# A change to a kernel

A Trainium2 kernel in raw Bass. Each change is traced through the code before it is run; then its result is given, and at the end why.

## The inputs

From the reference program:

~~~python
D_MODEL = 1024
BATCH = 1
SEQ = 256
DEPTH = 2
DEC_BATCH = 8
DEC_SEQ = 4
PAST_LEN = 2048
PAGE_SIZE = 128
N_MIXERS = 2
N_GLA_LAYERS = (DEPTH + 1) // 2
N_MLSTM_LAYERS = DEPTH // 2
N_DENSE_LAYERS = (DEPTH + 1) // 2
N_MOE_LAYERS = DEPTH // 2
QK_W = D_MODEL // 2
V_W = D_MODEL
GLA_HEADS = 4
GLA_DK = QK_W // GLA_HEADS
GLA_DV = V_W // GLA_HEADS
GLA_RANK = 16
GLA_TAU = 16.0
GLA_IN = 2 * QK_W + 2 * V_W + GLA_RANK
MLSTM_HEADS = 8
MLSTM_DK = QK_W // MLSTM_HEADS
MLSTM_DV = V_W // MLSTM_HEADS
GATE_CAP = 15.0
FORGET_BIAS = 3.0
MLSTM_IN = 2 * QK_W + 2 * V_W + 2 * MLSTM_HEADS
CHUNK = 64
D_FF = 2816
N_EXPERTS = 8
TOP_K = 2
D_FF_EXPERT = 3584
EPS = 1e-6
F32 = jnp.float32
kernel_name = 'gla_mlstm_hybrid_moe_decode_step'
~~~

The reference program's inputs, by name, type and shape:

~~~text
x_prompt: float32 [1, 256, 1024]
x_sample: float32 [8, 4, 1024]
state_gla_S: float32 [1, 8, 4, 128, 256]
state_mlstm_C: float32 [1, 8, 8, 64, 128]
state_mlstm_n: float32 [1, 8, 8, 64]
state_mlstm_m: float32 [1, 8, 8]
norm_mix: float32 [2, 1024]
norm_ffn: float32 [2, 1024]
norm_final: float32 [1024]
gla_w_in: float32 [1, 1024, 3088]
gla_w_a2: float32 [1, 16, 512]
gla_b_a: float32 [1, 512]
gla_g_norm: float32 [1, 4, 256]
gla_w_out: float32 [1, 1024, 1024]
mlstm_w_in: float32 [1, 1024, 3088]
mlstm_b_gate: float32 [1, 16]
mlstm_g_norm: float32 [1, 8, 128]
mlstm_w_out: float32 [1, 1024, 1024]
ffn_w_gu: float32 [1, 1024, 5632]
ffn_w_down: float32 [1, 2816, 1024]
moe_w_router: float32 [1, 1024, 8]
moe_b_router: float32 [1, 8]
moe_w_gu: float32 [1, 8, 1024, 7168]
moe_w_down: float32 [1, 8, 3584, 1024]
~~~

## The kernel

This version passes the check below. Parts that the changes do not touch are left out, as marked.

~~~python
from contextlib import ExitStack
import concourse.bass as bass
from concourse import mybir
F32 = mybir.dt.float32
F32R = mybir.dt.float32r
I32 = mybir.dt.int32
U32 = mybir.dt.uint32
ALU = mybir.AluOpType
ACT = mybir.ActivationFunctionType
AX_X = mybir.AxisListType.X
P = 128
D = 1024
KT = D // P
NP_, NB, NS = 256, 8, 4
NSM = NB * NS
T = NP_ + NSM
L = 64
NC = NP_ // L
TT = 3
TS = [(0, P), (P, P), (NP_, NSM)]
QK = 512
GH, GDV = 4, 256
MH, MDV = 8, 128
# ... lines 24 to 32 left out
SLOT = 2048
COLS = SLOT // KT
# ... lines 35 to 45 left out
STEPS = FE // WIDE
# ... lines 47 to 52 stand in the diff
    def use(name, bank):
        uses[name] = (bank, turns[bank])
        turns[bank] += 1
    use("par", 7)
    for kt in range(KT):
        use(f"x{kt}", kt % 7)
    for layer in range(2):
# ... lines 60 to 85 left out
        for tt in range(TT):
# ... lines 87 to 104 left out
        for tt in range(2):
            use(l + f"o{tt}a", 4)
            use(l + f"o{tt}b", 5)
# ... lines 108 to 116 stand in the diff
        for m in range(8):
            use(l + f"w{m}", 3 + m % 5)
        if layer == 0:
            use("Fss", 3)
            for f in range(FFT):
                base = 0 if (f % 2 == 0) else 4
# ... lines 123 to 128 left out
    for kt in range(KT):
        use(f"Mh{kt}", kt)
    for kt in range(KT):
# ... lines 132 to 139 left out
def trunk_kernel(nc, ins, outs):
    uses, static_turns = bank_plan()
    (y_p, y_s, S_p, C_p, n_p, m_p, S_s, C_s, n_s, m_s) = outs
    with ExitStack() as ctx:
        def sb(name, shape, dt=F32):
            return ctx.enter_context(nc.sbuf_tensor(name, shape, dt))
        def sem(name):
            return ctx.enter_context(nc.semaphore(name))
# ... lines 148 to 153 left out
        psum = [ctx.enter_context(nc.psum_tensor(f"bank{b}", [P, 512], F32)) for b in range(8)]
        ident = sb("ident", [P, P])
        ones = sb("ones", [P, P])
# ... lines 157 to 163 stand in the diff
        pair_row = sb("pair_row", [MH, 4, P])
# ... lines 165 to 182 left out
        eb = sb("eb", [P, 4, NC + NB])
        rows = sb("rows", [MH, 10, T])
        m_chunk = sb("m_chunk", [MH, 3, NC + NB])
        a_tok = sb("a_tok", [P, TT, 2, MH])
# ... lines 187 to 214 left out
        with nc.sbuf_tensor("work_split", [P, WORK], F32R) as work_split_mem:
            work_split = work_split_mem
        def area(at, *dims, rows_=P, of=None):
            n = 1
            for d in dims:
                n *= d
            v = (work if of is None else of)[0:rows_, at:at + n]
            if len(dims) == 2:
                v = v.rearrange("p (a b) -> p a b", a=dims[0])
            if len(dims) == 3:
                v = v.rearrange("p (a b c) -> p a b c", a=dims[0], b=dims[1])
            return v
        xtok = area(9216, TT, D)
        q0 = area(0, 4, T)
        k0 = area(1152, 4, T)
        cum = area(2304, 4, T)
        kend = area(3456, 4, T)
        t1 = area(4608, 4, T)
        t2 = area(5760, 4, T)
        o0 = area(4608, 8, T)
        sq0 = area(2304, 8, T)
# ... lines 236 to 246 stand in the diff
        dmp = area(5760, MH, P)
# ... lines 248 to 257 stand in the diff
        fw_hi = area(6912, HI_SLOTS, SLOT, of=work_split)
# ... lines 259 to 266 left out
        def es(name, shape, dt=F32):
            return expert_mem.enter_context(nc.sbuf_tensor(name, shape, dt))
# ... lines 269 to 293 left out
        hlo_ready = sem("hlo_ready")
# ... lines 295 to 309 left out
        cum_ready = sem("cum_ready")
# ... lines 311 to 319 stand in the diff
        f_ready = sem("f_ready")
# ... lines 321 to 325 left out
        mexp_ready = sem("mexp_ready")
# ... lines 327 to 344 left out
        fmean_ready = sem("fmean_ready")
# ... lines 346 to 355 stand in the diff
        def expert_slot(j):
# ... lines 357 to 359 left out
        def full(name):
            b, k = uses[name]
            return bank_full[b], k + 1
        def copied(name):
            b, k = uses[name]
            return bank_free[b], k + 1
# ... lines 366 to 402 left out
        def by_half(ap, a):
            return ap.rearrange("(j a) k v -> a k j v", a=2)[a]
# ... lines 405 to 485 left out
        def _(gp):
# ... lines 487 to 491 left out
            def keep(t, op, pattern, mult, base=0, fill=0.0):
                c(gp.affine_select(out=t, in_=t, compare_op=op, fill=fill, base=base, pattern=pattern,
                                   channel_multiplier=mult))
# ... lines 495 to 505 left out
            c(gp.memset(causal_s[:, :], 1.0))
# ... lines 507 to 514 stand in the diff
            c(gp.memset(drop[:, :], 0.0))
# ... lines 516 to 530 left out
            c(gp.memset(tab_gate[:, :], 0.0))
# ... lines 532 to 538 stand in the diff
                    gp.wait_ge(fhi_ready, PART_BEFORE[g] + n + 1)
                    gp.tensor_tensor(lo, raw, hi.bitcast(F32), ALU.subtract).then_inc(mlo_ready, 1)
# ... lines 541 to 569 stand in the diff
            for a in range(2):
                gp.dma_start(by_half(C_p[0, 0], a), C1[64 * a:64 * a + 64, 0]).then_inc(prompt_C_stored, 16)
            for b in range(NB):
# ... lines 573 to 582 stand in the diff
            gp.wait_ge(n_new_ready, 1)
# ... lines 584 to 587 left out
            gp.dma_start(m_s[0].rearrange("b h -> h b"), m_chunk[:, 1, NC:NC + NB], allow_slow_non_contiguous=True).then_inc(small_stored, 16)
# ... lines 589 to 596 stand in the diff
            def begin(name):
                b, k = uses[name]
                if k:
                    pe.wait_ge(bank_free[b], k)
                return psum[b]
            def end(mm, name):
                mm.then_inc(bank_full[uses[name][0]], 1)
# ... lines 604 to 634 left out
            def three(out, w_hi_, w_lo_, x_hi, x_lo, first, last):
                pe.matmul(out, w_hi_, x_hi, start=first, stop=False, skip_group_check=True)
                pe.matmul(out, w_hi_, x_lo, start=False, stop=False, skip_group_check=True)
                return pe.matmul(out, w_lo_, x_hi, start=False, stop=last, skip_group_check=True)
# ... lines 639 to 651 left out
            def mixer_qk(l, which):
                g = 2 * int(l[1])
                pe.wait_ge(hlo_ready, KT * (g + 1))
                for m in range(4):
                    if m % 2 == 0:
                        hi, lo = split_weights(g, KT)
# ... lines 658 to 663 left out
            def values(l):
                for s in range(D // COLS):
                    hi, lo = split_weights(2 * int(l[1]), KT)
# ... lines 667 to 675 stand in the diff
                    pe.wait_ge(*copied(f"{l}v{D // COLS - 1}{tt}"))
# ... lines 677 to 696 left out
            pe.wait_ge(*copied("L0lr"))
# ... lines 698 to 700 left out
            mixer_qk("L0", "k")
# ... lines 702 to 710 stand in the diff
                if tt == 1:
# ... lines 712 to 725 left out
            def update_sample(l, b, n_before):
                pe.wait_ge(kb_ready, n_before + b + 1)
                for half, x in enumerate("ab"):
                    name = f"{l}us{b}{x}"
                    bk = begin(name)
# ... lines 731 to 737 stand in the diff
                for half, name in enumerate(names):
# ... lines 739 to 769 left out
            pe.wait_ge(*copied("L0sc1"))
# ... lines 771 to 773 left out
            r_pair("L0", 6)
# ... lines 775 to 790 stand in the diff
                mm = pe.matmul(bk[0:MH, 0:T], head_col[:, g // 2, :], sq0[:, g, :], start=(g == 0), stop=(g == 7))
# ... lines 792 to 799 left out
            for c in range(FBLK):
                for x in "gu":
                    hi, lo = split_weights(1, KT)
# ... lines 803 to 813 left out
            for c in range(D // COLS):
                banks = [begin(f"Fw{2 * c + m}") for m in range(2)]
                for g, (f0, k) in enumerate(DG):
                    hi, lo = split_weights(1, k)
# ... lines 818 to 830 left out
            mixer_qk("L1", "q")
# ... lines 832 to 852 stand in the diff
# ... lines 853 to 865 left out
            for tt in range(TT):
                pe.wait_ge(*copied(f"L1kt{tt}"))
            bk = begin("L1nu")
# ... lines 869 to 875 stand in the diff
            decay_and_scores(2, NP_, NSM, [""], 1)
# ... lines 877 to 906 left out
            pe.wait_ge(*copied("L1sc2"))
            own_part(2, NSM, lambda g: P1s[:, g, :], ["L1o2"])
            den_own(2, NP_, NSM, P1s)
            pe.wait_ge(norm_ready, NC + 1)
# ... lines 911 to 926 stand in the diff
                mm = pe.matmul(bk[0:MH, 0:T], head_col[:, g, :], sq1[:, g, :], start=(g == 0), stop=(g == 7))
# ... lines 928 to 1053 left out
        def _(ac):
            chain = [0]
            def step(ins_):
                chain[0] += 1
                ins_.then_inc(a_chain, 1)
                ac.wait_ge(a_chain, chain[0])
            def take(name):
                b, k = uses[name]
                ac.wait_ge(bank_full[b], k + 1)
                return psum[b]
            def free(ins_, name):
                ins_.then_inc(bank_free[uses[name][0]], 1)
# ... lines 1066 to 1077 left out
            def first_bits(g, n):
                raw, hi, _ = split_parts(g, n)
# ... lines 1080 to 1084 left out
            def input_hi(i, dst):
                for kt in range(KT):
                    ac.wait_ge(h_ready, KT * i + kt + 1)
                    ac.activation(dst[:, kt, :], hT[:, kt, :], ACT.Copy).then_inc(hhi_ready, 1)
            def head_norm(n):
                ac.wait_ge(mean_ready, n)
                ac.activation(rows[:, 1, :], rows[:, 0, :], ACT.Abs_reciprocal_sqrt, bias=zero[0:MH]).then_inc(rowx_ready, 1)
            def values(l):
# ... lines 1093 to 1101 stand in the diff
                if tt < 2:
# ... lines 1103 to 1131 left out
            ac.activation(t1[:, :, :], cum[:, :, :], ACT.Exp, bias=zero, scale=1 / TAU).then_inc(dec_ready, 1)
            ac.activation(t2[:, :, :], t2[:, :, :], ACT.Exp, bias=zero, scale=1 / TAU).then_inc(dec_ready, 1)
            ac.activation(eb[:, :, 0:NC], cum[:, :, L - 1:NP_:L], ACT.Exp, bias=zero, scale=1 / TAU).then_inc(dec_ready, 1)
            ac.activation(eb[:, :, NC:NC + NB], cum[:, :, NP_ + NS - 1:T:NS], ACT.Exp, bias=zero, scale=1 / TAU).then_inc(dec_ready, 1)
# ... lines 1136 to 1141 stand in the diff
            output("L0", o0, 0)
# ... lines 1143 to 1148 stand in the diff
            ac.wait_ge(*full("L0sc2"))
# ... lines 1150 to 1152 left out
            ac.wait_ge(gated_ready, 8)
# ... lines 1154 to 1161 stand in the diff
                    ac.wait_ge(*copied(f"Fu{f - 2}"))
# ... lines 1163 to 1193 left out
                    first_bits(2, 5 + m // 2)
# ... lines 1195 to 1200 stand in the diff
                ac.activation(v, v, ACT.Exp, bias=zero[0:n]).then_inc(dexp_ready, 1)
# ... lines 1202 to 1206 left out
            output("L1", num, 0)
# ... lines 1208 to 1213 stand in the diff
            ac.wait_ge(qw_ready, 8)
            for h in range(MH):
                ac.activation(sq1[:, h, :], num[:, h, :], ACT.Square, bias=zero).then_inc(osq_ready, 1)
# ... lines 1217 to 1272 left out
        def _(ve):
            chain = [0]
            def step(ins_):
                chain[0] += 1
                ins_.then_inc(v_chain, 1)
                ve.wait_ge(v_chain, chain[0])
            def take(name):
                b, k = uses[name]
                ve.wait_ge(bank_full[b], k + 1)
                return psum[b]
            def free(ins_, name):
                ins_.then_inc(bank_free[uses[name][0]], 1)
            def free_step(ins_, name):
                free(ins_, name)
                ve.wait_ge(*copied(name))
            def stt(out, a, s, b, op0, op1):
                return ve.scalar_tensor_tensor(out=out, in0=a, scalar=s, in1=b, op0=op0, op1=op1)
# ... lines 1290 to 1308 left out
            def residual(prefix, tiles_):
                for m in tiles_:
                    name = f"{prefix}{m}"
                    free(ve.tensor_tensor(xT[:, m, :], xT[:, m, :], take(name)[:, 0:T], ALU.add), name)
# ... lines 1313 to 1322 stand in the diff
                    for a in range(tiles_):
                        g = tiles_ * h + a
                        ins_ = stt(o[:, g, :], o[:, g, :], par[:, g0 + g:g0 + g + 1], bk[:, 0:T], ALU.mult, ALU.mult)
                    free_step(ins_, f"{l}nb{h}")
                    for a in range(tiles_):
                        g = tiles_ * h + a
                        ve.wait_ge(*copied(f"{l}r{g}"))
                        ve.tensor_tensor(o[:, g, :], o[:, g, :], gate_r[:, g, :], ALU.mult).then_inc(gated_ready, 1)
            for kt in range(KT):
# ... lines 1332 to 1337 stand in the diff
                free_step(ve.tensor_scalar(t1[:, h, :], take(f"L0z{h}")[:, 0:T], par[:, 32 + h:33 + h], None, ALU.add), f"L0z{h}")
                stt(t2[:, h, :], t1[:, h, :], -1.0, t1[:, h, :], ALU.mult, ALU.max).then_inc(abs_ready, 1)
# ... lines 1340 to 1350 left out
            for (out, _), (x, last) in zip(chunks(t2), chunks(cum)):
                ve.tensor_tensor(out, last, x, ALU.subtract).then_inc(cum_ready, 1)
            for m in range(4):
                ve.wait_ge(*copied(f"L0q{m}"))
            ve.wait_ge(dec_ready, 1)
            ve.tensor_tensor(q0[:, :, :], q0[:, :, :], t1[:, :, :], ALU.mult).then_inc(qg_ready, 1)
            for m in range(4):
# ... lines 1358 to 1378 stand in the diff
                    bk = take(name)
# ... lines 1380 to 1382 left out
                    for a in range(2):
                        h = 2 * half + a
# ... lines 1385 to 1402 stand in the diff
            step(stt(rows[:, 2, :], rows[:, 0, :], -0.5, rows[:, 1, :], ALU.mult, ALU.mult))
            step(ve.tensor_tensor(rows[:, 2, :], rows[:, 2, :], rows[:, 1, :], ALU.mult))
            stt(rows[:, 0, :], rows[:, 2, :], 1.5, rows[:, 1, :], ALU.add, ALU.mult).then_inc(f_ready, 1)
            ve.tensor_copy(m_chunk[:, 2, 0:1], rows[:, 2, 0:1]).then_inc(bank_free[uses["L0ns"][0]], 1)
            gated("L0", o0, GH, 2, 36)
            def last_bits(n):
                raw, hi, lo = split_parts(1, n)
# ... lines 1410 to 1416 left out
            for f in range(FFT):
# ... lines 1418 to 1422 left out
                ve.tensor_tensor(ffa_lo[:, f, :], ffp[:, f % 2, :], ffa_hi[:, f, :].bitcast(F32), ALU.subtract).then_inc(ffa_ready, 1)
                if f % 2:
                    last_bits(f + 3)
            for c in range(D // COLS):
                for g in range(len(DG)):
                    n = 2 * FBLK + len(DG) * (c + 1) + g
                    if n < N_FFN:
# ... lines 1430 to 1435 stand in the diff
            step(ve.tensor_scalar(rows[:, 0:2, :], rows[:, 0:2, :], CAPG, None, ALU.mult))
            stt(rows[:, 2, :], rows[:, 1, :], -1.0, rows[:, 1, :], ALU.mult, ALU.max).then_inc(fabs_ready, 1)
# ... lines 1438 to 1449 left out
            def both(out, x, y, op):
                for t0, t1_, c0, n in ((0, NP_, 0, NC), (NP_, T, NC, NB)):
                    w = (t1_ - t0) // n
                    ins_ = ve.tensor_tensor(rows[:, out, t0:t1_].rearrange("p (c t) -> p c t", c=n),
# ... lines 1454 to 1459 left out
            step(ve.tensor_scalar(rows[:, 4, :], rows[:, 9, :], -1.0, None, ALU.mult))
# ... lines 1461 to 1469 stand in the diff
                for a in range(2):
                    r = slice(64 * a, 64 * a + 64)
# ... lines 1472 to 1477 stand in the diff
                def weighted(c, lo, hi):
                    w = a_tok[lo:hi, tt, 1, :].unsqueeze(2).broadcast_to([hi - lo, MH, 64])
                    return ve.tensor_tensor(kz[lo:hi, c, :].rearrange("p (h k) -> p h k", h=MH),
                                            bk[lo:hi, :].rearrange("p (h k) -> p h k", h=MH), w, ALU.mult)
                if tt < 2:
# ... lines 1483 to 1489 stand in the diff
                per = MH // halves
# ... lines 1491 to 1510 left out
            for a in range(2):
                step(ve.tensor_tensor(qn[:, a::2, :].rearrange("p j (b i) -> p j b i", b=NB),
# ... lines 1513 to 1520 stand in the diff
                    r = slice(64 * a, 64 * a + 64)
                    o = C[r, 2 * half:2 * half + 2, :]
                    ins_ = ve.tensor_tensor(o, o, v[r, :, a, :], ALU.add)
                return ins_
            for c in range(NC):
# ... lines 1526 to 1536 left out
                ve.tensor_tensor(n_cols[:, (c + 1) % 2].rearrange("p (j a) m -> p j a m", a=2),
                                 head_col[:, :, :].rearrange("p (j a) m -> p j a m", a=2),
# ... lines 1539 to 1557 stand in the diff
            ve.wait_ge(mean_ready, 2)
            ve.wait_ge(rowx_ready, 2)
            polish(rows[:, 0, :], rows[:, 1, :], rows[:, 2, :], step)
# ... lines 1561 to 1568 stand in the diff
            ve.memset(selT[:, :], 0.0).then_inc(pad_zero, 1)
# ... lines 1570 to 1706 left out
def kernel(**inputs):
# ... lines 1708 to 1712 left out
    arrays, ins, outs = {}, {}, []
# ... lines 1714 to 1716 left out
        ins[name] = nc.dram_tensor(f"in_{name}_dram", a.shape, _mybir.dt.from_np(a.dtype), kind="ExternalInput").ap()
    for i, shape in enumerate(_OUTS):
        outs.append(nc.dram_tensor(f"out_{i}_dram", shape, _mybir.dt.float32, kind="ExternalOutput").ap())
# ... lines 1720 to 1722 left out
~~~

## The check

Each version is built for the chip and then run in the instruction-level simulator with its race detector on. The run must end, and the outputs must be finite and agree with the reference within bounds. A version can fail by a data race, a semaphore race, a deadlock, NaN or inf, wrong values, a read of memory that it has not written, or a refusal by the build. The simulator fills memory that was never written with NaN and refuses most reads of bytes that still belong to an earlier tile.

## Change 1, to the kernel above

~~~diff
--- before.py
+++ after.py
@@ -47,6 +47,7 @@
 HALF = KT // 2
 PER = 6 * STEPS
 WORK = 24576
+STACK = 3 * NSM
 BIG = 1024.0
 def bank_plan():
     uses, turns = {}, [0] * 8
@@ -108,9 +109,13 @@
         use(l + "o2", 4)
         if layer == 1:
             use("L1den", 3)
+        use(l + "in0", 0)
+        if layer == 0:
+            use(l + "in1", 1)
         for b in range(NB):
-            use(l + f"us{b}a", 6)
-            use(l + f"us{b}b", 7)
+            pair = (6, 7) if b % 2 == 0 else (2, 3) if layer == 0 else (1, 2)
+            use(l + f"us{b}a", pair[0])
+            use(l + f"us{b}b", pair[1])
         use(l + "ns", 5)
         for h in range(GH if layer == 0 else MH):
             use(l + f"nb{h}", h % 3)
@@ -157,7 +162,7 @@
         before = sb("before", [P, P])
         causal = sb("causal", [P, P])
         causal_s = sb("causal_s", [NSM, NSM])
-        batch_of = sb("batch_of", [NSM, NB])
+        batch_of = sb("batch_of", [3 * NSM, NB])
         going = sb("going", [P, T])
         drop = sb("drop", [MH, T])
         head_row = sb("head_row", [MH, MH, P])
@@ -236,11 +241,25 @@
         gate_r = area(6912, 8, T)
         v_tok = area(9216, TT, D)
         kz = area(12288, NC + 1, QK)
+        v3 = area(23552, D, rows_=STACK, of=work_split)
+        kb = area(9216, 2, QK, rows_=STACK, of=work_split)
+        k3_0 = area(3456, QK, rows_=STACK, of=work_split)
+        qm0_mem = area(1152, NB * (GH * NSM + NS))
+        qm0 = qm0_mem[:, 0:NB * GH * NSM].rearrange("p (b h t) -> p b h t", b=NB, h=GH)
+        mx_hi = area(6912, KT, STACK, of=work_split)
+        mx_lo = area(7680, KT, STACK, of=work_split)
+        kx = area(8448, 4, STACK)
+        rowx = area(8832, 2, STACK, rows_=MH)
+        o_tok0 = area(2304, D, rows_=NSM)
+        Ss = [area(at, GH, GDV) for at in (18048, 19072, 20096, 21120, 22144, 13056, 14848, 17024)]
+        k3_1 = area(22528, QK, rows_=STACK, of=work_split)
+        qm1_mem = area(4608, NB * (MH * NSM + NS))
+        qm1 = qm1_mem[:, 0:NB * MH * NSM].rearrange("p (b g t) -> p b g t", b=NB, g=MH)
+        o_tok1 = area(10240, 4 * MDV, rows_=2 * NSM)
+        Cs = [area(18176 + 512 * b, 4, MDV) for b in range(NB)]
         P0 = area(14848, 2, GH, P)
         P0s = area(14848 + 1024, GH, NSM, rows_=NSM)
         S0 = area(16000, 2, GH, GDV)
-        Ss = area(18048, 3, GH, GDV)
-        kb = area(21120, 2, QK, rows_=NSM)
         qz = area(0, MH, T)
         qwz = area(2304, MH, T)
         k1 = area(4608, 4, T)
@@ -248,10 +267,9 @@
         P1 = area(14848, 2, MH, P)
         P1s = area(14848 + 2048, MH, NSM, rows_=NSM)
         C1 = area(17152, 2, 4, MDV)
-        Cs = area(18176, 3, 4, MDV)
-        qn = area(19712, MH, NSM)
-        num = area(22144, MH, T)
-        sq1 = area(0, MH, T)
+        qn = area(22272, MH, NSM)
+        num = area(0, MH, T)
+        sq1 = area(4608, MH, T)
         mh_hi = area(12288, KT, T, of=work_split)
         mh_lo = area(14592, KT, T, of=work_split)
         mw_hi = area(16896, HI_SLOTS, SLOT, of=work_split)
@@ -311,9 +329,18 @@
         dec_ready = sem("dec_ready")
         qg_ready = sem("qg_ready")
         kend_ready = sem("kend_ready")
-        S_loaded = [sem(f"S_loaded{i}") for i in range(3)]
-        S_stored = [sem(f"S_stored{i}") for i in range(3)]
+        S_loaded = [sem(f"S_loaded{b}") for b in range(NB)]
+        S_stored = sem("S_stored")
         kb_ready = sem("kb_ready")
+        mx_ready = sem("mx_ready")
+        kx_ready = sem("kx_ready")
+        rowx_stacked = sem("rowx_stacked")
+        v3hi_ready = sem("v3hi_ready")
+        k3hi_ready = sem("k3hi_ready")
+        k3_ready = sem("k3_ready")
+        qm_ready = sem("qm_ready")
+        inter_read = sem("inter_read")
+        C_scaled = sem("C_scaled")
         osq_ready = sem("osq_ready")
         mean_ready = sem("mean_ready")
         rowx_ready = sem("rowx_ready")
@@ -346,10 +373,11 @@
         finv_ready = sem("finv_ready")
         out_ready = sem("out_ready")
         out_stored = sem("out_stored")
-        N_CONST = 36
+        N_CONST = 40
         N_FIRST = 5
         N_SMALL = 16 * 17
-        S_LOADS = [3, 3, 2]
+        S_DONE = 16 * NB
+        C_DONE = S_DONE + 32 * NB
         def slot(i):
             s = i % RING
             return ring[:, s * SLOT:(s + 1) * SLOT], s
@@ -507,8 +535,10 @@
             keep(causal_s[:, :], ALU.is_ge, [[1, NSM]], -1)
             keep(causal_s[:, :].rearrange("p (c t) -> p c t", c=NB), ALU.is_ge, [[-NS, NB], [0, NS]], 1)
             c(gp.memset(batch_of[:, :], 1.0))
-            keep(batch_of[:, :], ALU.is_ge, [[-NS, NB]], 1)
-            keep(batch_of[:, :], ALU.is_ge, [[NS, NB]], -1, base=NS - 1)
+            for r in range(3):
+                third = batch_of[r * NSM:(r + 1) * NSM, :]
+                keep(third, ALU.is_ge, [[-NS, NB]], 1)
+                keep(third, ALU.is_ge, [[NS, NB]], -1, base=NS - 1)
             c(gp.memset(going[:, :], 1.0))
             c(gp.memset(going[:, 0:NP_:L], 0.0))
             c(gp.memset(going[:, NP_:T:NS], 0.0))
@@ -532,7 +562,7 @@
             c(gp.memset(st[:, :, :], 1.0))
             assert made[0] == N_CONST, made[0]
             def load_S(b):
-                gp.dma_start(Ss[:, b % 3], ins["state_gla_S"][0, b].rearrange("h k v -> k h v")).then_inc(S_loaded[b % 3], 16)
+                gp.dma_start(Ss[b], ins["state_gla_S"][0, b].rearrange("h k v -> k h v")).then_inc(S_loaded[b], 16)
             def mixer_lo(g):
                 for n in range(N_QKV):
                     raw, hi, lo = split_parts(g, n)
@@ -541,29 +571,30 @@
                 gp.wait_ge(*full(f"L{g // 2}v{D // COLS - 1}{TT - 1}"))
                 gp.memset(kz[:, :, :], 0.0).then_inc(kz_zero, 1)
             mixer_lo(0)
-            for b in range(3):
+            for b in range(5):
                 load_S(b)
+            gp.wait_ge(*full("L0up3b"))
+            load_S(5)
+            load_S(6)
             gp.wait_ge(*copied(f"L0up{NC - 1}a"))
             gp.wait_ge(*copied(f"L0up{NC - 1}b"))
+            gp.wait_ge(*full("L0o1b"))
+            load_S(7)
             gp.dma_start(S_p[0, 0].rearrange("h k v -> k h v"), S0[:, 0]).then_inc(prompt_S_stored, 16)
             for b in range(NB):
                 gp.wait_ge(*copied(f"L0us{b}a"))
                 gp.wait_ge(*copied(f"L0us{b}b"))
-                gp.dma_start(S_s[0, b].rearrange("h k v -> k h v"), Ss[:, b % 3]).then_inc(S_stored[b % 3], 16)
-                if b + 3 < NB:
-                    gp.wait_ge(S_stored[b % 3], 16 * (b // 3 + 1))
-                    load_S(b + 3)
-            for i in range(3):
-                gp.wait_ge(S_stored[i], 16 * S_LOADS[i])
+                gp.dma_start(S_s[0, b].rearrange("h k v -> k h v"), Ss[b]).then_inc(S_stored, 16)
+            gp.wait_ge(S_stored, S_DONE)
             gp.wait_ge(prompt_S_stored, 16)
             def load_C(b):
                 for a in range(2):
-                    gp.dma_start(Cs[64 * a:64 * a + 64, b % 3], by_half(ins["state_mlstm_C"][0, b], a))\
-                        .then_inc(S_loaded[b % 3], 16)
+                    gp.dma_start(Cs[b][64 * a:64 * a + 64], by_half(ins["state_mlstm_C"][0, b], a))\
+                        .then_inc(S_loaded[b], 16)
             gp.wait_ge(*full("Fw7"))
             gp.memset(area(0, 2 * MH * T), 0.0).then_inc(qz_zero, 1)
             mixer_lo(2)
-            for b in range(3):
+            for b in range(NB):
                 load_C(b)
             gp.wait_ge(*copied(f"L1up{NC - 1}a"))
             gp.wait_ge(*copied(f"L1up{NC - 1}b"))
@@ -573,10 +604,7 @@
                 gp.wait_ge(*copied(f"L1us{b}a"))
                 gp.wait_ge(*copied(f"L1us{b}b"))
                 for a in range(2):
-                    gp.dma_start(by_half(C_s[0, b], a), Cs[64 * a:64 * a + 64, b % 3]).then_inc(S_stored[b % 3], 16)
-                if b + 3 < NB:
-                    gp.wait_ge(S_stored[b % 3], 16 * (S_LOADS[b % 3] + 2 * (b // 3) + 2))
-                    load_C(b + 3)
+                    gp.dma_start(by_half(C_s[0, b], a), Cs[b][64 * a:64 * a + 64]).then_inc(S_stored, 16)
             gp.wait_ge(norm_ready, NC)
             for a in range(2):
                 gp.dma_start(n_p[0, 0].rearrange("(j a) k -> a k j", a=2)[a], n_st[64 * a:64 * a + 64, 0], allow_slow_non_contiguous=True).then_inc(small_stored, 16)
@@ -589,8 +617,7 @@
             gp.dma_start(m_p[0, 0].rearrange("(h a) -> h a", a=1), m_chunk[:, 1, NC - 1:NC], allow_slow_non_contiguous=True).then_inc(small_stored, 16)
             gp.wait_ge(small_stored, 16 * 12)
             gp.wait_ge(prompt_C_stored, 32)
-            for i in range(3):
-                gp.wait_ge(S_stored[i], 16 * 3 * S_LOADS[i])
+            gp.wait_ge(S_stored, C_DONE)
         @block.tensor
         def _(pe):
             taken = [0]
@@ -667,9 +694,13 @@
                     for tt, (t0, n) in enumerate(TS):
                         name = f"{l}v{s}{tt}"
                         bk = begin(name)
+                        m = n if tt < 2 else STACK
+                        if tt == 2 and s == 0:
+                            pe.wait_ge(mx_ready, 1 + int(l[1]))
                         for kt in range(KT):
-                            mm = three(bk[0:n, 0:COLS], mh_hi[:, kt, t0:t0 + n], mh_lo[:, kt, t0:t0 + n], hi[:, kt, :], lo[:, kt, :],
-                                       kt == 0, kt == KT - 1)
+                            x_hi = mh_hi[:, kt, t0:t0 + n] if tt < 2 else mx_hi[:, kt, :]
+                            x_lo = mh_lo[:, kt, t0:t0 + n] if tt < 2 else mx_lo[:, kt, :]
+                            mm = three(bk[0:m, 0:COLS], x_hi, x_lo, hi[:, kt, :], lo[:, kt, :], kt == 0, kt == KT - 1)
                         end(mm, name)
             def values_ready(l):
                 for tt in range(TT):
@@ -702,9 +733,14 @@
             values("L0")
             pe.wait_ge(kend_ready, 1)
             for tt, (t0, n) in enumerate(TS):
+                if tt == 2:
+                    pe.wait_ge(kx_ready, 1)
                 bk = begin(f"L0kt{tt}")
                 for h in range(GH):
-                    mm = pe.transpose(bk[0:n, h * P:(h + 1) * P], kend[:, h, t0:t0 + n], ident[:, :])
+                    if tt < 2:
+                        mm = pe.transpose(bk[0:n, h * P:(h + 1) * P], kend[:, h, t0:t0 + n], ident[:, :])
+                    else:
+                        mm = pe.transpose(bk[0:STACK, h * P:(h + 1) * P], kx[:, h, :], ident[:, :])
                 end(mm, f"L0kt{tt}")
             pe.wait_ge(qg_ready, 2)
             for tt, (t0, n) in enumerate(TS):
@@ -731,7 +767,7 @@
                     for h in range(2):
                         g = 2 * half + h
                         mm = pe.matmul(bk[:, h * 256:(h + 1) * 256], kb[:, b % 2, g * P:(g + 1) * P],
-                                       v_tok[0:NSM, 2, g * 256:(g + 1) * 256], start=True, stop=True)
+                                       v3[:, g * 256:(g + 1) * 256], start=True, stop=True)
                     end(mm, name)
             def own_part(tt, n, scores, names):
                 per = 8 // len(names)
@@ -775,16 +811,23 @@
             inter0(3, True)
             pe.wait_ge(*copied("L0sc2"))
             own_part(2, NSM, lambda g: P0s[:, g // 2, :], ["L0o2"])
+            pe.wait_ge(qm_ready, 1)
+            for s in range(D // COLS):
+                pe.wait_ge(*copied(f"L0v{s}2"))
+            inter = [begin(f"L0in{x}") for x in range(2)]
             for b in range(NB):
-                pe.wait_ge(S_loaded[b % 3], 16 * (b // 3 + 1))
-                bk = psum[uses["L0o2"][0]]
-                for g in range(8):
-                    o = g * NSM + b * NS
-                    mm = pe.matmul(bk[:, o:o + NS], Ss[:, b % 3, g // 2, (g % 2) * P:(g % 2 + 1) * P],
-                                   q0[:, g // 2, NP_ + b * NS:NP_ + (b + 1) * NS], start=False, stop=True, skip_group_check=True)
-                if b == NB - 1:
-                    end(mm, "L0o2")
+                pe.wait_ge(S_loaded[b], 16)
+                for h in range(GH):
+                    mm = pe.matmul(inter[h // 2][0:NSM, (h % 2) * GDV:(h % 2 + 1) * GDV], qm0[:, b, h, :], Ss[b][:, h, :],
+                                   start=(b == 0 and h % 2 == 0), stop=(b == NB - 1), skip_group_check=True)
+                    if b == NB - 1 and h % 2:
+                        end(mm, f"L0in{h // 2}")
                 update_sample("L0", b, 0)
+            for g in range(8):
+                pe.wait_ge(*copied(f"L0in{g // 4}"))
+                mm = pe.matmul(psum[uses["L0o2"][0]][:, g * NSM:(g + 1) * NSM], o_tok0[:, g * P:(g + 1) * P], ident[0:NSM, 0:NSM],
+                               start=False, stop=True, skip_group_check=True)
+            end(mm, "L0o2")
             bk = begin("L0ns")
             for g in range(8):
                 pe.wait_ge(osq_ready, g // 2 + 1)
@@ -832,21 +875,29 @@
             mixer_qk("L1", "k")
             values("L1")
             pe.wait_ge(mexp_ready, 1)
+            pe.wait_ge(rowx_stacked, 1)
             bk = begin("L1at")
             for tt, (t0, n) in enumerate(TS):
                 for a, r in enumerate((2, 7)):
                     c = (2 * tt + a) * MH
-                    mm = pe.transpose(bk[0:n, c:c + MH], rows[:, r, t0:t0 + n], ident[0:MH, 0:MH])
+                    if tt < 2:
+                        mm = pe.transpose(bk[0:n, c:c + MH], rows[:, r, t0:t0 + n], ident[0:MH, 0:MH])
+                    else:
+                        mm = pe.transpose(bk[0:STACK, c:c + MH], rowx[:, a, :], ident[0:MH, 0:MH])
             end(mm, "L1at")
             for j in range(4):
                 bk = begin(f"L1wb{j}")
                 end(pe.matmul(bk[:, 0:T], pair_row[:, j, :], rows[:, 5, :], start=True, stop=True), f"L1wb{j}")
             for m in range(4):
                 pe.wait_ge(*copied(f"L1k{m}"))
+            pe.wait_ge(kx_ready, 2)
             for tt, (t0, n) in enumerate(TS):
                 bk = begin(f"L1kt{tt}")
                 for j in range(4):
-                    mm = pe.transpose(bk[0:n, j * P:(j + 1) * P], k1[:, j, t0:t0 + n], ident[:, :])
+                    if tt < 2:
+                        mm = pe.transpose(bk[0:n, j * P:(j + 1) * P], k1[:, j, t0:t0 + n], ident[:, :])
+                    else:
+                        mm = pe.transpose(bk[0:STACK, j * P:(j + 1) * P], kx[:, j, :], ident[:, :])
                 end(mm, f"L1kt{tt}")
             def decay_and_scores(tt, t0, n, parts, halves):
                 per = MH // halves
@@ -869,7 +920,7 @@
             for j in range(4):
                 for c in range(NC):
                     pe.matmul(bk[:, j * 12 + c:j * 12 + c + 1], kz[:, c, j * P:(j + 1) * P], ones[:, 0:1], start=True, stop=True)
-                mm = pe.matmul(bk[:, j * 12 + NC:(j + 1) * 12], kz[0:NSM, NC, j * P:(j + 1) * P], batch_of[:, :], start=True, stop=True)
+                mm = pe.matmul(bk[:, j * 12 + NC:(j + 1) * 12], kz[0:NSM, NC, j * P:(j + 1) * P], batch_of[0:NSM, :], start=True, stop=True)
             end(mm, "L1nu")
             decay_and_scores(1, P, P, "01", 2)
             r_pair("L1", 2)
@@ -911,16 +962,22 @@
             for g in range(MH):
                 mm = pe.matmul(den[0:MH, NP_:T], head_col[:, g, :], qn[:, g, :], start=False, stop=True, skip_group_check=True)
             end(mm, "L1den")
+            pe.wait_ge(qm_ready, 2)
+            for s in range(D // COLS):
+                pe.wait_ge(*copied(f"L1v{s}2"))
+            inter = begin("L1in0")
             for b in range(NB):
-                pe.wait_ge(S_loaded[b % 3], 16 * (S_LOADS[b % 3] + 2 * (b // 3) + 2))
-                bk = psum[uses["L1o2"][0]]
-                for g in range(MH):
-                    o = g * NSM + b * NS
-                    mm = pe.matmul(bk[:, o:o + NS], Cs[:, b % 3, g // 2, :], qwz[:, g, NP_ + b * NS:NP_ + (b + 1) * NS],
-                                   start=False, stop=True, skip_group_check=True)
-                if b == NB - 1:
-                    end(mm, "L1o2")
+                pe.wait_ge(S_loaded[b], 16 + 32)
+                for j in range(4):
+                    mm = pe.matmul(inter[0:2 * NSM, j * MDV:(j + 1) * MDV], qm1[:, b, 2 * j:2 * j + 2, :], Cs[b][:, j, :],
+                                   start=(b == 0 and j == 0), stop=(b == NB - 1), skip_group_check=True)
+                mm.then_inc(inter_read, 1)
                 update_sample("L1", b, NB)
+            pe.wait_ge(*copied("L1in0"))
+            for j in range(4):
+                mm = pe.matmul(psum[uses["L1o2"][0]][:, 2 * j * NSM:2 * (j + 1) * NSM], o_tok1[:, j * P:(j + 1) * P],
+                               ident[0:2 * NSM, 0:2 * NSM], start=False, stop=True, skip_group_check=True)
+            end(mm, "L1o2")
             bk = begin("L1ns")
             for g in range(MH):
                 pe.wait_ge(osq_ready, GH + g + 1)
@@ -1093,9 +1150,19 @@
                 for s in range(D // COLS):
                     for tt, (t0, n) in enumerate(TS):
                         name = f"{l}v{s}{tt}"
-                        free(ac.activation(v_tok[0:n, tt, s * COLS:(s + 1) * COLS], take(name)[0:n, 0:COLS], ACT.Copy), name)
+                        cols = slice(s * COLS, (s + 1) * COLS)
+                        if tt < 2:
+                            free(ac.activation(v_tok[0:n, tt, cols], take(name)[0:n, 0:COLS], ACT.Copy), name)
+                        else:
+                            ac.activation(v_tok[0:n, tt, cols], take(name)[0:n, 0:COLS], ACT.Copy)
+                            ac.activation(v3[:, cols], psum[uses[name][0]][0:STACK, 0:COLS], ACT.Copy).then_inc(v3hi_ready, 1)
                     if s == 0:
                         first_bits(2 * int(l[1]), 7)
+            def sample_keys(l, b, n_before):
+                if b >= 2:
+                    ac.wait_ge(*full(f"{l}us{b - 2}b"))
+                ac.activation(kb[:, b % 2, :], (k3_0 if l == "L0" else k3_1)[:, :].bitcast(F32), ACT.Copy,
+                              scale=batch_of[:, b:b + 1]).then_inc(kb_ready, 1)
             def gate(l, m, func):
                 free(ac.activation(gate_r[:, m, :], take(f"{l}r{m}")[:, 0:T], func, bias=zero), f"{l}r{m}")
             def output(l, o, tt):
@@ -1136,6 +1203,7 @@
             ac.wait_ge(qg_ready, 1)
             ac.activation(t1[:, :, :], cum[:, :, :], ACT.Exp, bias=zero, scale=-1 / TAU).then_inc(dec_ready, 1)
             values("L0")
+            ac.activation(k3_0[:, :], take("L0kt2")[0:STACK, :], ACT.Copy).then_inc(k3hi_ready, 1)
             for m in range(4):
                 gate("L0", m, ACT.Silu)
             ac.wait_ge(qg_ready, 2)
@@ -1143,6 +1211,12 @@
             for m in range(4, 8):
                 gate("L0", m, ACT.Silu)
             output("L0", o0, 1)
+            ac.wait_ge(*full("L0up3b"))
+            ac.wait_ge(*copied("L0kt2"))
+            for b in range(NB):
+                sample_keys("L0", b, 0)
+            for x in range(2):
+                free(ac.activation(o_tok0[:, x * 512:(x + 1) * 512], take(f"L0in{x}")[0:NSM, :], ACT.Copy), f"L0in{x}")
             output("L0", o0, 2)
             ac.wait_ge(*copied("L0o2"))
             ac.wait_ge(*copied("L0o1b"))
@@ -1154,8 +1228,7 @@
             for n in range(HI_SLOTS):
                 first_bits(1, n)
             norm(1, "Fss", "L0w", "L0r7")
-            for i in range(3):
-                ac.wait_ge(S_stored[i], 16 * S_LOADS[i])
+            ac.wait_ge(S_stored, S_DONE)
             input_hi(1, h_hi)
             for f in range(FFT):
                 if f >= 2:
@@ -1195,6 +1268,8 @@
             ac.wait_ge(mexpo_ready, 1)
             ac.activation(rows[:, 5:8, :], rows[:, 5:8, :], ACT.Exp, bias=zero[0:MH]).then_inc(mexp_ready, 1)
             values("L1")
+            ac.wait_ge(*copied("L1kt2"))
+            ac.activation(k3_1[:, :], kz[0:STACK, NC, :], ACT.Copy).then_inc(k3hi_ready, 1)
             for tt, (t0, n) in enumerate(TS):
                 ac.wait_ge(dmp_ready, tt + 1)
                 v = dmp[0:n, :, 0:n]
@@ -1208,6 +1283,18 @@
             gate("L1", 6, ACT.Sigmoid)
             gate("L1", 7, ACT.Sigmoid)
             output("L1", num, 1)
+            ac.wait_ge(*full("L1up3b"))
+            ac.wait_ge(k3_ready, 1)
+            sample_keys("L1", 0, NB)
+            sample_keys("L1", 1, NB)
+            for b in range(NB):
+                ac.wait_ge(inter_read, b + 1)
+                for j in range(4):
+                    ins_ = ac.activation(Cs[b][:, j, :], Cs[b][:, j, :], ACT.Copy, scale=eb[:, j, NC + b:NC + b + 1])
+                ins_.then_inc(C_scaled, 1)
+                if b + 2 < NB:
+                    sample_keys("L1", b + 2, NB)
+            free(ac.activation(o_tok1[:, :], take("L1in0")[0:2 * NSM, :], ACT.Copy), "L1in0")
             output("L1", num, 2)
             ac.wait_ge(*copied("L1o2"))
             ac.wait_ge(*copied("L1o1b"))
@@ -1313,10 +1400,19 @@
             def over_heads(m, n):
                 p = m.shape[0]
                 return m.unsqueeze(1).broadcast_to([p, n, m.shape[1]])
-            def sample_keys(l, b, n_before):
-                if b >= 2:
-                    ve.wait_ge(*full(f"{l}us{b - 2}b"))
-                ve.tensor_scalar(kb[:, b % 2, :], kz[0:NSM, NC, :], batch_of[:, b:b + 1], None, ALU.mult).then_inc(kb_ready, 1)
+            def stacked(out, x):
+                p, n = x.shape[0], x.shape[1]
+                return ve.tensor_copy(out.rearrange("p k (r t) -> p k r t", r=3), x.unsqueeze(2).broadcast_to([p, n, 3, NSM]))
+            def stack_inputs(i):
+                ve.wait_ge(hlo_ready, KT * (i + 1))
+                stacked(mx_hi[:, :, :], mh_hi[:, :, NP_:T])
+                stacked(mx_lo[:, :, :], mh_lo[:, :, NP_:T]).then_inc(mx_ready, 1)
+            def values_lo(l, n_before):
+                for s in range(D // COLS):
+                    name = f"{l}v{s}2"
+                    ve.wait_ge(v3hi_ready, n_before + s + 1)
+                    v = v3[NSM:2 * NSM, s * COLS:(s + 1) * COLS]
+                    free(ve.tensor_tensor(v, psum[uses[name][0]][NSM:2 * NSM, 0:COLS], v.bitcast(F32), ALU.subtract), name)
             def gated(l, o, heads, tiles_, g0):
                 for h in range(heads):
                     bk = take(f"{l}nb{h}")
@@ -1332,6 +1428,7 @@
                 free(ve.tensor_copy(xT[:, kt, :], take(f"x{kt}")[:, 0:T]), f"x{kt}")
             free_step(ve.tensor_copy(par[:, :], take("par")[:, 0:52]), "par")
             norm(0, "L0ss", (mh_hi, mh_lo))
+            stack_inputs(0)
             ve.wait_ge(const_ready, N_CONST)
             ve.wait_ge(small_loaded, N_SMALL)
             for h in range(4):
@@ -1358,21 +1455,24 @@
                 ve.wait_ge(*copied(f"L0k{m}"))
             ve.wait_ge(dec_ready, 2)
             ve.tensor_tensor(kend[:, :, :], k0[:, :, :], t2[:, :, :], ALU.mult).then_inc(kend_ready, 1)
+            ve.wait_ge(kend_ready, 1)
+            stacked(kx[:, :, :], kend[:, :, NP_:T]).then_inc(kx_ready, 1)
             ve.wait_ge(dec_ready, 5)
             ve.tensor_tensor(k0[:, :, :], k0[:, :, :], t1[:, :, :], ALU.mult).then_inc(qg_ready, 1)
+            values_lo("L0", 0)
             ve.wait_ge(kz_zero, 1)
             for tt in range(2):
                 bk = take(f"L0kt{tt}")
                 ve.tensor_copy(kz[0:64, 2 * tt, :], bk[0:64, :])
                 free(ve.tensor_copy(kz[64:128, 2 * tt + 1, :], bk[64:128, :]), f"L0kt{tt}")
-            free_step(ve.tensor_copy(kz[0:NSM, NC, :], take("L0kt2")[0:NSM, :]), "L0kt2")
+            ve.wait_ge(k3hi_ready, 1)
+            k_lo = k3_0[2 * NSM:STACK, :]
+            free(ve.tensor_tensor(k_lo, take("L0kt2")[2 * NSM:STACK, :], k_lo.bitcast(F32), ALU.subtract), "L0kt2")
             for tt in range(TT):
                 n = TS[tt][1]
                 out, m = (P0[:, tt], causal) if tt < 2 else (P0s, causal_s)
                 free(ve.tensor_tensor(out, take(f"L0sc{tt}")[0:n, 0:GH * n].rearrange("p (h t) -> p h t", h=GH),
                                       over_heads(m[:, :], GH), ALU.mult), f"L0sc{tt}")
-            sample_keys("L0", 0, 0)
-            sample_keys("L0", 1, 0)
             for c in range(NC):
                 for half, x in enumerate("ab"):
                     name = f"L0up{c}{x}"
@@ -1385,18 +1485,21 @@
                         ins_ = stt(S0[:, (c + 1) % 2, h, :], S0[:, c % 2, h, :], eb[:, h, c:c + 1], bk[:, a * 256:(a + 1) * 256],
                                    ALU.mult, ALU.add)
                     free_step(ins_, name)
+                if c == 0:
+                    ve.wait_ge(*full("L0sc2"))
+                    step(ve.memset(qm0_mem, 0.0))
+                    out = qm0_mem.rearrange("p (b x) -> p b x", b=NB)[:, :, 0:GH * NSM].rearrange("p b (h t) -> p b h t", h=GH)[:, :, :, 0:NS]
+                    ve.tensor_copy(out, q0[:, :, NP_:T].rearrange("p h (b i) -> p b h i", b=NB)).then_inc(qm_ready, 1)
             for b in range(NB):
-                ve.wait_ge(S_loaded[b % 3], 16 * (b // 3 + 1))
+                ve.wait_ge(S_loaded[b], 16)
                 for half, x in enumerate("ab"):
                     name = f"L0us{b}{x}"
                     bk = take(name)
                     for a in range(2):
                         h = 2 * half + a
-                        ins_ = stt(Ss[:, b % 3, h, :], Ss[:, b % 3, h, :], eb[:, h, NC + b:NC + b + 1], bk[:, a * 256:(a + 1) * 256],
+                        ins_ = stt(Ss[b][:, h, :], Ss[b][:, h, :], eb[:, h, NC + b:NC + b + 1], bk[:, a * 256:(a + 1) * 256],
                                    ALU.mult, ALU.add)
                     free(ins_, name)
-                if b + 2 < NB:
-                    sample_keys("L0", b + 2, 0)
             ve.tensor_scalar(rows[:, 0, :], take("L0ns")[0:MH, 0:T], 1.0 / GDV, EPS, ALU.mult, ALU.add).then_inc(mean_ready, 1)
             ve.wait_ge(mean_ready, 1)
             ve.wait_ge(rowx_ready, 1)
@@ -1430,6 +1533,7 @@
                         last_bits(n)
                 residual("Fw", (2 * c, 2 * c + 1))
             norm(2, "L1ss", (mh_hi, mh_lo))
+            stack_inputs(2)
             free(ve.tensor_scalar(rows[:, 0, :], take("L1gi")[0:MH, 0:T], b_i[:, 0:1], None, ALU.add), "L1gi")
             free(ve.tensor_scalar(rows[:, 1, :], take("L1gf")[0:MH, 0:T], b_f[:, 0:1], None, ALU.add), "L1gf")
             ve.wait_ge(tanh_ready, 2)
@@ -1461,9 +1565,15 @@
             both(5, 4, m_before, ALU.add)
             ve.tensor_tensor(rows[:, 6, :], rows[:, 4, :], rows[:, 3, :], ALU.subtract)
             both(7, 2, lambda c0, n: last_of(4, c0 == 0), ALU.add).then_inc(mexpo_ready, 1)
+            ve.wait_ge(mexp_ready, 1)
+            stacked(rowx[:, 0:1, :], rows[:, 2:3, NP_:T])
+            stacked(rowx[:, 1:2, :], rows[:, 7:8, NP_:T]).then_inc(rowx_stacked, 1)
+            for m in range(4):
+                ve.wait_ge(*copied(f"L1k{m}"))
+            stacked(kx[:, :, :], k1[:, :, NP_:T]).then_inc(kx_ready, 1)
             bk = take("L1at")
             ve.tensor_copy(a_tok[:, 0:2], bk[:, 0:4 * MH].rearrange("p (t a h) -> p t a h", t=2, a=2))
-            free_step(ve.tensor_copy(a_tok[0:NSM, 2], bk[0:NSM, 4 * MH:6 * MH].rearrange("p (a h) -> p a h", a=2)), "L1at")
+            free_step(ve.tensor_copy(a_tok[0:STACK, 2], bk[0:STACK, 4 * MH:6 * MH].rearrange("p (a h) -> p a h", a=2)), "L1at")
             for j in range(4):
                 ve.wait_ge(*copied(f"L1q{j}"))
                 bk = take(f"L1wb{j}")
@@ -1472,6 +1582,7 @@
                     ve.tensor_tensor(qwz[r, 2 * j + a, :], qz[r, 2 * j + a, :], bk[r, 0:T], ALU.mult).then_inc(qw_ready, 1)
                 ve.tensor_copy(eb[:, j, 0:NC], bk[:, L - 1:NP_:L])
                 free_step(ve.tensor_copy(eb[:, j, NC:NC + NB], bk[:, NP_ + NS - 1:T:NS]), f"L1wb{j}")
+            values_lo("L1", D // COLS)
             ve.wait_ge(kz_zero, 2)
             for tt in range(TT):
                 bk = take(f"L1kt{tt}")
@@ -1483,7 +1594,10 @@
                     weighted(2 * tt, 0, 64)
                     free_step(weighted(2 * tt + 1, 64, 128), f"L1kt{tt}")
                 else:
-                    free_step(weighted(NC, 0, NSM), "L1kt2")
+                    free_step(weighted(NC, 0, STACK), "L1kt2")
+            ve.wait_ge(k3hi_ready, 2)
+            k_lo = k3_1[2 * NSM:STACK, :]
+            ve.tensor_tensor(k_lo, kz[2 * NSM:STACK, NC, :], k_lo.bitcast(F32), ALU.subtract).then_inc(k3_ready, 1)
             def weights_of(tt):
                 n = TS[tt][1]
                 halves = 2 if tt < 2 else 1
@@ -1513,8 +1627,10 @@
                                       qwz[:, a::2, NP_:T].rearrange("p j (b i) -> p j b i", b=NB), ns_b, ALU.mult))
             step(ve.tensor_tensor(n_new[:, :, :], n_sm[:, :, :], eb[:, :, NC:NC + NB], ALU.mult))
             ve.tensor_tensor(n_new[:, :, :], n_new[:, :, :], n_inc[:, :, NC:NC + NB], ALU.add).then_inc(n_new_ready, 1)
-            sample_keys("L1", 0, NB)
-            sample_keys("L1", 1, NB)
+            ve.wait_ge(*full("L1sc2"))
+            step(ve.memset(qm1_mem, 0.0))
+            out = qm1_mem.rearrange("p (b x) -> p b x", b=NB)[:, :, 0:MH * NSM].rearrange("p b (g t) -> p b g t", g=MH)[:, :, :, 0:NS]
+            ve.tensor_copy(out, qwz[:, :, NP_:T].rearrange("p g (b i) -> p b g i", b=NB)).then_inc(qm_ready, 1)
             def add_memory(C, bk, half):
                 v = bk[:, :].rearrange("p (j a v) -> p j a v", j=2, a=2)
                 for a in range(2):
@@ -1539,19 +1655,14 @@
                                  n_st[:, (c + 1) % 2, :].unsqueeze(2).unsqueeze(3).broadcast_to([P, 4, 2, MH]), ALU.mult)\
                     .then_inc(norm_ready, 1)
             ve.tensor_copy(m_chunk[:, 2, 0:1], m_chunk[:, 1, 0:1]).then_inc(norm_ready, 1)
-            for b in range(NB):
-                C = Cs[:, b % 3]
-                ve.wait_ge(S_loaded[b % 3], 16 * (S_LOADS[b % 3] + 2 * (b // 3) + 2))
-                ve.wait_ge(*full(f"L1us{b}a"))
-                step(ve.tensor_tensor(C, C, eb[:, :, NC + b].unsqueeze(2).broadcast_to([P, 4, MDV]), ALU.mult))
-                for half, x in enumerate("ab"):
-                    free(add_memory(C, take(f"L1us{b}{x}"), half), f"L1us{b}{x}")
-                if b + 2 < NB:
-                    sample_keys("L1", b + 2, NB)
             free_step(ve.tensor_copy(rows[:, 8, :], take("L1den")[0:MH, 0:T]), "L1den")
             step(stt(rows[:, 9, :], rows[:, 8, :], -1.0, rows[:, 8, :], ALU.mult, ALU.max))
             step(ve.tensor_tensor(rows[:, 9, :], rows[:, 9, :], rows[:, 6, :], ALU.max))
             step(ve.reciprocal(rows[:, 9, :], rows[:, 9, :]))
+            for b in range(NB):
+                ve.wait_ge(C_scaled, b + 1)
+                for half, x in enumerate("ab"):
+                    free(add_memory(Cs[b], take(f"L1us{b}{x}"), half), f"L1us{b}{x}")
             free_step(ve.tensor_tensor(rows[:, 0, :], take("L1ns")[0:MH, 0:T], rows[:, 9, :], ALU.mult), "L1ns")
             step(ve.tensor_tensor(rows[:, 0, :], rows[:, 0, :], rows[:, 9, :], ALU.mult))
             ve.tensor_scalar(rows[:, 0, :], rows[:, 0, :], 1.0 / MDV, EPS, ALU.mult, ALU.add).then_inc(mean_ready, 1)
@@ -1561,8 +1672,7 @@
             ve.tensor_tensor(rows[:, 0, :], rows[:, 1, :], rows[:, 9, :], ALU.mult).then_inc(f_ready, 1)
             gated("L1", num, MH, 1, 44)
             residual("L1w", range(KT))
-            for i in range(3):
-                ve.wait_ge(S_stored[i], 16 * 3 * S_LOADS[i])
+            ve.wait_ge(S_stored, C_DONE)
             ve.wait_ge(prompt_C_stored, 32)
             ve.memset(h_tok[:, 2, :], 0.0).then_inc(tok_cleared, 1)
             ve.memset(x_acc[:, 2, :], 0.0)
~~~

### Trace

1. Hunks in order.
- `STACK = 96`. Bank plan: `in0` on bank 0, `in1` on bank 1, `us` on (6,7) alternating with (2,3) in layer 0 or (1,2) in layer 1. The printed plan hunk does not touch the `v` banks.
- `batch_of` gets 96 rows. New areas: `v3, kb, k3_0, qm0, mx_*, kx, rowx, o_tok*, k3_1, qm1`, eight `Ss`, eight `Cs`. `qn, num, sq1` move. New semaphores; `N_CONST` 40; one `S_stored`.
- Pool: three mask thirds; loads and stores of eight states.
- PE: stacked value and key transposes, token-major state product, transposing adds into `o2`.
- ACT: `v3`, `k3_*`, `sample_keys`, `o_tok*`, scaling of `Cs`.
- DVE: stacking, `values_lo`, low parts of keys, `qm*`, shorter sample loops, `L1den` earlier.

2. Constants. Two `keep` calls become six, so 36 + 4 = 40. The mask thirds start at partitions 0, 32 and 64. `S_DONE` = 128 for eight stores; `C_DONE` = 128 + 256 = 384 for sixteen more. `S_loaded[b]` reaches 16, then 48, and PE waits for `16 + 32`. Every wait takes the whole sum in flight. Closed.

3. Is the `qm0` scatter right? The write stride is 132 per b, the read stride 128. Element (b,h,i) is at 132b + 32h + i = 128b + 32h + (4b+i). For b=0 that is tokens 0..3, for b=3 tokens 12..15, for b=7 it ends at 924+96+3 = 1023, inside 1024. `qm1` with 260 against 256 ends at 1820+224+3 = 2047. Both are diagonal and `memset` fills the rest.

4. PSUM flags. `start=(b == 0 and h % 2 == 0)` clears the bank once; the second head then finds clear bits and overwrites, and later b add. The Trainium skill's PSUM page gives this idiom. The `o2` transposes use `start=False` onto `own_part`'s sums. Values agree: key rows hi,hi,lo meet value rows hi,lo,hi.

5. Layer 0 areas. `Ss[5]` is 13056..14080, inside `kz`, and `load_S(5)` waits `full("L0up3b")`. `Ss[7]` is 17024..18048, the second `S0`; its load waits `copied` of up3 and `full("L0o1b")`. `Ss[6]` covers `P0` (14848..15872); whether `own_part(1)` precedes up3 stands in lines left out. `qm0` covers 1152..2208 in `k0` and waits `full("L0sc2")`. `k3_0` covers `kend`, and ACT writes it only after `take("L0kt2")`, which follows PE's transposes and, through `kx_ready`, DVE's read. `kb` covers `v_tok[:,0]` and waits up3b. No failure is printed here.

6. Layer 1 areas. `Cs[7]` ends at 22272 where `qn` begins; `qn` ends at 22528 where `k3_1` begins; `v3` begins at 23552. `num` shares layout (8, 288) with `qz`: token columns 0..127 of `num` replace columns of `qz` whose scores are done, and likewise later. `sq1` at 4608..6912 covers `qm1`, whose reads end before `L1o2` is full, and ACT squares after `output("L1", num, 2)`. Closed.

7. Layer 1 sample loop. b=0: PE does the state product and increments `inter_read` to 1, ACT scales, DVE adds and frees 6,7. b=2 needs those banks, and none of these waits lies behind it. b=7: ACT waits `inter_read` 8, which PE gives before `update_sample`. `L1den` is ended by PE before that loop, so DVE's earlier take does not block. Closed.

8. Who frees the value banks now? Before, ACT freed all twelve `v{s}{tt}`. Now for `tt == 2` ACT only increments `v3hi_ready`, and DVE's `values_lo` does `free(..., name)`. Layer 0: DVE reaches `values_lo("L0", 0)` after `dec_ready` 5, which ACT gives before `values("L0")`, and after q and k copies that precede the values on PE. So DVE frees bank by bank while PE continues. No cycle.

9. Layer 1, same question. DVE order: `stacked(rowx…)`, `stacked(kx…)`, `bk = take("L1at")`, four `take(f"L1wb{j}")`, and only then `values_lo("L1", D // COLS)`. PE order: `values("L1")`, then `begin("L1at")`, then `L1wb0..3`. DVE thus frees no `L1v{s}2` bank until PE has finished all twelve value groups, `L1at` and the four `L1wb`.

10. Can the banks bear that? `begin` waits `bank_free[b]` at the full earlier turn count. With s = 0, PE fills v00, v01, v02; nine value groups follow, then five further uses. Twelve groups over eight banks must reuse some. The four `tt == 2` banks would have to be four separate banks, unused by every later value group and by `L1at` and all `L1wb`, leaving four banks for the remaining groups. A rotation (3s+tt) mod 8 puts v02 on bank 2 and v31 (index 10) on bank 2 again; a rotation of six puts v22 there. PE then waits for DVE's free of v02, and DVE waits for `full("L1at")`. ACT, in `values("L1")`, waits for PE's next group.

11. Does another line free v02? ACT's `tt == 2` branch has none, and `values_lo` is the sole place for it. The `use` lines for `v` are left out, so a plan with dedicated banks is not excluded. Before the change all twelve were freed promptly by ACT, so nothing called for such a plan, and the diff adds none. The suspicion stays open and is strong.

12. Weighing. Arithmetic, semaphore totals and overlays close where printed. The placement of `values_lo("L1", ...)` copies the layer 0 position, but in layer 1 five takes of later PE groups stand in front. Under most bank assignments this is a certain cycle PE → DVE → PE in layer 1, met on every schedule. The expectation is a hang, with the hidden `v` bank plan as the remaining doubt.

Verdict before the run: it deadlocks (chance of passing: 42 in 100).

### Result

The version deadlocked.

~~~text
DeadlockException: Deadlock detected!
simulate(): machine quiescent with 55 timeline(s) still parked — deadlock:
  core 0 I-1158: parked on SemWait { wait: SyncWait { sync_type: semaphore, id: 124, ant_name: Some("bank_full0"), wait_mode: sem_ge_imm, wait_value: Some(34), wait_reg: None }, receive_overhead_ns: 35 }
  core 0 I-192: parked on SemWait { wait: SyncWait { sync_type: semaphore, id: 124, ant_name: Some("bank_full0"), wait_mode: sem_ge_imm, wait_value: Some(32), wait_reg: None }, receive_overhead_ns: 0 }
  core 0 I-4319: parked on SemWait { wait: SyncWait { sync_type: semaphore, id: 132, ant_name: Some("bank_free0"), wait_mode: sem_ge_imm, wait_value: Some(31), wait_reg: None }, receive_overhead_ns: 29 }
~~~

## Trying a fix

Steps 9 and 10 found it: `bank_free0` >= 31 is likely PE's `begin` after an unfreed `L1v{s}2`, `bank_full0` >= 32 ACT's next value `take`, and >= 34 DVE's `take("L1at")`. The repair must put the freeing `values_lo("L1", D // COLS)` ahead of that take.

~~~diff
--- before.py
+++ after.py
@@ -1572,4 +1572,5 @@
                 ve.wait_ge(*copied(f"L1k{m}"))
             stacked(kx[:, :, :], k1[:, :, NP_:T]).then_inc(kx_ready, 1)
+            values_lo("L1", D // COLS)
             bk = take("L1at")
             ve.tensor_copy(a_tok[:, 0:2], bk[:, 0:4 * MH].rearrange("p (t a h) -> p t a h", t=2, a=2))
@@ -1583,5 +1584,4 @@
                 ve.tensor_copy(eb[:, j, 0:NC], bk[:, L - 1:NP_:L])
                 free_step(ve.tensor_copy(eb[:, j, NC:NC + NB], bk[:, NP_ + NS - 1:T:NS]), f"L1wb{j}")
-            values_lo("L1", D // COLS)
             ve.wait_ge(kz_zero, 2)
             for tt in range(TT):
~~~

DVE now waits only for `v3hi_ready` 5 to 8 and frees each `L1v{s}2` while PE is still in `values("L1")`. `rowx_stacked` and `kx_ready` are given before that, so PE finds them later, and no count changes. The operands of `values_lo` do not depend on `L1at`. The remaining risk is a race or a second wait cycle in the layer 1 sample loop, which this run never reached, or an overlay with left-out code. Chance of passing: 77 in 100.

The patched version deadlocked.

~~~text
DeadlockException: Deadlock detected!
simulate(): machine quiescent with 26 timeline(s) still parked — deadlock:
  Core 0: PE waits for ACT, ACT waits for PE.
  The program has branches, so an instruction said to be still to come may never run.
  Core 0: PE is stuck at I-4945 (Matmult, kernel.py:978): bank_free0 (Sem132) is 36 and must be >= 37. ACT I-6674 (Activation, kernel
~~~

### A second try, on top of the first

The first fault is gone: PE has left `values("L1")` and now stands in the layer 1 sample part, where another fault shows. Counting on from the numbered hunk, line 978 is the matmul after `pe.wait_ge(*copied("L1in0"))`. Its free must come from ACT's `o_tok1` activation, whose `take("L1in0")` waits for `bank_full0` 37; the message is cut there, so that half is read from the code. Layer 0 calls `end` for `L0in0` and `L0in1`, but the new layer 1 loop has only `mm.then_inc(inter_read, 1)`: the change dropped `end` for `L1in0`. The repair must raise `bank_full0` at the last product, since later bank 0 takes count it too. It replaces the eighth `inter_read`, and ACT waits for `full("L1in0")` there, so each matmul keeps one increment.

~~~diff
--- before.py
+++ after.py
@@ -972,5 +972,8 @@
                     mm = pe.matmul(inter[0:2 * NSM, j * MDV:(j + 1) * MDV], qm1[:, b, 2 * j:2 * j + 2, :], Cs[b][:, j, :],
                                    start=(b == 0 and j == 0), stop=(b == NB - 1), skip_group_check=True)
-                mm.then_inc(inter_read, 1)
+                if b == NB - 1:
+                    end(mm, "L1in0")
+                else:
+                    mm.then_inc(inter_read, 1)
                 update_sample("L1", b, NB)
             pe.wait_ge(*copied("L1in0"))
@@ -1289,5 +1292,8 @@
             sample_keys("L1", 1, NB)
             for b in range(NB):
-                ac.wait_ge(inter_read, b + 1)
+                if b == NB - 1:
+                    ac.wait_ge(*full("L1in0"))
+                else:
+                    ac.wait_ge(inter_read, b + 1)
                 for j in range(4):
                     ins_ = ac.activation(Cs[b][:, j, :], Cs[b][:, j, :], ACT.Copy, scale=eb[:, j, NC + b:NC + b + 1])
~~~

`inter_read` now ends at 7, and ACT's waits ask for 1 to 7 and then for the full bank. PE gives that before `update_sample("L1", 7, NB)`, whose keys were made at b = 5, so no cycle forms. ACT can then copy `o_tok1` and free bank 0, which lets PE end `L1o2`. What remains is the tail that no run has reached: the sample columns of `num`, `sq1` in its new place and the value comparison. Chance of passing: 80 in 100.

The patched version passed the check.

The pass confirms both repairs together: the early `values_lo` and an `end` for `L1in0`. The patch cures the faults and gives up nothing of the change; it was not run on a chip. The first try's names for the waits of 32 and 34 guessed at left-out `use` lines. The second message gives I-4945 as PE's and I-6674 as ACT's, so I-192 and I-1158 likely belong to streams built before PE's, such as Pool's. The first try also says that each `L1v{s}2` is freed while PE is still in `values("L1")`; the last one, `L1v32`, is freed only after PE has finished its last value group.

## Why change 1 failed

A bank's free belongs ahead of any wait of the same engine for work that PE does only after it reuses that bank. Before the change ACT freed all twelve value tiles inside `values`, in PE's order, and waited for nothing later in between.

The second fault has its own rule. A bank's turns are counted, so each turn needs exactly one `bank_full` increment. Before the change the state product added straight into `L1o2`, whose `end` stood in the loop. The new tile `L1in0` got a `begin` and no `end`. Giving it the increment in place of the eighth of `inter_read` also keeps the count right for later tiles on bank 0.

Both rules rest on one in-order stream per engine with counted semaphores, which is in the code and the Trainium skill's architecture page. These are real semaphore waits, so a chip would hang as well.

The trace in hindsight. The forecast was right. Steps 9 and 10 decided it. Step 10's rotations were guesses, since the `use` lines for the value tiles are left out. The first try settles step 11's doubt about dedicated banks: only `values_lo` was moved, and PE then got past `values("L1")`. Step 7 is false in its final "Closed": it followed `inter_read` but did not ask what raises `bank_full` for `L1in0`. Step 12's statement that the semaphore totals close where printed is false for the same reason. The trace thus missed a second certain hang, which the first try's run met and the patched version removes. Step 5 left the order of `own_part(1)` to unprinted lines.

To carry over. When the freeing of a PSUM bank moves to another engine, list that engine's earlier takes against the producer's next turns on the bank. Match every new `begin` with an `end` of the same name, or with one other `bank_full` increment for its turn.
